# A change to a kernel

A Trainium2 kernel in Tile. Each change is traced through the code before it is run; then its result is given, and at the end why.

## The inputs

From the reference program:

~~~python
D_MODEL = 2048
BATCH = 1
SEQ = 512
DEPTH = 2
CHUNK = 64
Q_BLOCK = 128
MIX_WIDTH = D_MODEL
DIFF_WIDTH = MIX_WIDTH // 2
MLA_WIDTH = MIX_WIDTH - DIFF_WIDTH
DIFF_HEAD_DIM = 64
DIFF_HEADS = DIFF_WIDTH // (2 * DIFF_HEAD_DIM)
MLA_V_DIM = 128
MLA_HEADS = MLA_WIDTH // MLA_V_DIM
MLA_NOPE = 128
MLA_ROPE = 64
MLA_Q_LORA = 512
MLA_KV_LORA = 256
ROPE_BASE = 10000.0
REL_BUCKETS = 32
REL_MAX_DIST = 128
N_BIAS_HEADS = 2 * DIFF_HEADS
EPS = 1e-6
NEG = -1e30
SPLIT_SIZES = (
    DIFF_HEADS * 2 * DIFF_HEAD_DIM,
    DIFF_HEADS * 2 * DIFF_HEAD_DIM,
    DIFF_HEADS * 2 * DIFF_HEAD_DIM,
    MLA_Q_LORA,
    MLA_KV_LORA,
    MLA_ROPE,
    MIX_WIDTH,
)
IN_WIDTH = sum(SPLIT_SIZES)
kernel_name = 'hybrid_diffattn_mla_chunk_causal'
_drawn_inputs = setup_inputs
def setup_inputs(seed: int = 0) -> dict:
    key = jax.random.key(seed)
    ks = jax.random.split(key, 12)
    def nrm(k, shape, s):
        return jax.random.normal(k, shape, jnp.float32) * s
    return {
        'x': nrm(ks[0], (BATCH, SEQ, D_MODEL), 1.0),
        'norm_g': 1.0 + nrm(ks[1], (DEPTH, D_MODEL), 0.02),
        'w_in': nrm(ks[2], (DEPTH, D_MODEL, IN_WIDTH), D_MODEL ** -0.5),
        'diff_lambda': nrm(ks[3], (DEPTH, 4, DIFF_HEAD_DIM), 0.1),
        'diff_subln_g': 1.0 + nrm(ks[4], (DEPTH, 2 * DIFF_HEAD_DIM), 0.02),
        'mla_q_norm_g': 1.0 + nrm(ks[5], (DEPTH, MLA_Q_LORA), 0.02),
        'mla_w_q_b': nrm(ks[6], (DEPTH, MLA_Q_LORA, MLA_HEADS * (MLA_NOPE + MLA_ROPE)), MLA_Q_LORA ** -0.5),
        'mla_kv_norm_g': 1.0 + nrm(ks[7], (DEPTH, MLA_KV_LORA), 0.02),
        'mla_w_kv_b': nrm(ks[8], (DEPTH, MLA_KV_LORA, MLA_HEADS * (MLA_NOPE + MLA_V_DIM)), MLA_KV_LORA ** -0.5),
        'w_out': nrm(ks[9], (DEPTH, MIX_WIDTH, D_MODEL), MIX_WIDTH ** -0.5),
        'rel_bias': nrm(ks[10], (REL_BUCKETS, N_BIAS_HEADS), 0.2),
        'final_norm_g': 1.0 + nrm(ks[11], (D_MODEL,), 0.02),
    }
def setup_inputs(seed=0):
    import zlib
    import numpy as np
    out = dict(_drawn_inputs(seed))
    spreads = {}
    factors = {'norm_g': 3.033,
     'diff_lambda': 3.33,
     'diff_subln_g': 6.784,
     'mla_q_norm_g': 8.0,
     'mla_kv_norm_g': 8.0,
     'final_norm_g': 2.907}
    for name, (base, spread) in spreads.items():
        noise = np.random.default_rng([zlib.crc32(name.encode()), seed]).standard_normal(out[name].shape)
        drawn = base * np.exp(spread * noise) if base else spread * noise
        out[name] = __import__('jax').numpy.asarray(drawn.astype(out[name].dtype))
    for name, factor in factors.items():
        out[name] = (out[name] * factor).astype(out[name].dtype)
    return out
~~~

## The kernel

This version passes the check below.

~~~python
import math
from contextlib import ExitStack
import numpy as np
import concourse.bass as bass
import concourse.tile as tile
from concourse import mybir
from concourse._compat import with_exitstack
from concourse.masks import make_identity
F32 = mybir.dt.float32
F32R = mybir.dt.float32r
AF = mybir.ActivationFunctionType
ALU = mybir.AluOpType
AX = mybir.AxisListType
P = 128
S = 512
NSB = S // P
D = 2048
KD = D // P
DEPTH = 2
CHUNK = 64
DH = 64
HEADS = 8
NOPE = 128
ROPE = 64
QL = 512
KVL = 256
QH = NOPE + ROPE
BUCKETS = 32
MAX_DIST = 128
MAPS = 16
EPS = 1e-6
NEG = -1e30
LOW = -3.0e38
NVEC = 640
O_DQ, O_DK, O_DV, O_CQ, O_CKV, O_GATE = 0, 1024, 2048, 3072, 3584, 3904
RAW, BUFS = 2, 4
DLAG = (0, 1, 2, 3, 5)
MLAG = (0, 2, 3, 4)
PACE = 1.365
SQ_DVE = (0, 2)
EDGE = ((11, 13, 19, 21), (17, 23, 25, 28))
MIX_NORM = (-0.11, 0.63)
MIX_DIFF = (0.08, 1.0)
MIX_LAST = (0.05, 0.95)
MIX_LAT = (0.09, 0.97)
MIX_QR = (0.4, 1.0)
MIX_MLA = ((0.0, 1.0), (0.03, 1.0), (0.03, 1.0), (0.0, 1.0))
@with_exitstack
def tile_hybrid_trunk(ctx, tc, x, norm_g, w_in, diff_lambda, diff_subln_g, mla_q_norm_g,
                      mla_w_q_b, mla_kv_norm_g, mla_w_kv_b, w_out, rel_bias, final_norm_g,
                      onehot, cos2, sin1, out):
    nc = tc.nc
    x = x[0]
    out = out[0]
    sp = nc.sync
    def pool(name, bufs, space=None):
        kw = {} if space is None else {"space": space}
        return ctx.enter_context(tc.tile_pool(name=name, bufs=bufs, **kw))
    const = pool("const", 1)
    big = pool("big", 16)
    rawp = pool("raw", RAW)
    whip = pool("whi", BUFS)
    wlop = pool("wlo", BUFS)
    vp = pool("v", 2)
    smp = pool("sm", 4)
    ptp = pool("pt", 2)
    bip = pool("bias", 2)
    tp = pool("tmp", 4)
    op = pool("o", 2)
    stp = pool("st", 14)
    keep = pool("keep", 4)
    krp = pool("kr", 1)
    klp = pool("kl", 2)
    pj = pool("pj", 4, bass.MemoryType.PSUM)
    at = pool("at", 4, bass.MemoryType.PSUM)
    dr = pool("dr", 1, bass.MemoryType.DRAM)
    def B(shape, dtype, name):
        return big.tile(shape, dtype, tag="B", name=name)
    def T(name, pl=None, tag="T"):
        return (pl or tp).tile([P, 512], F32, tag=tag, name=name)
    def stat(name):
        return stp.tile([P, 8], F32, tag="st", name=name)
    def bank(name):
        return at.tile([P, 512], F32, tag="at", name=name)
    def acopy(out, in_, scale=1.0):
        nc.scalar.activation(out, in_, AF.Copy, scale=scale)
    units = []
    def add_unit(srcs, nk, w):
        units.append((srcs, nk, w))
        return len(units) - 1
    def in_units(l, cols, nk):
        w = sum(c for _, c in cols)
        ids = []
        for k0 in range(0, KD, nk):
            n = min(nk, KD - k0)
            srcs, off = [], 0
            for c0, cw in cols:
                srcs.append((off, cw, w_in[l, k0 * P:(k0 + n) * P, c0:c0 + cw].rearrange("(k p) c -> p k c", p=P)))
                off += cw
            ids.append((add_unit(srcs, n, w), k0, n))
        return ids
    def out_units(l, c, kbase):
        ids = []
        for k0 in range(0, 8, 2):
            r0 = (kbase + k0) * P
            src = w_out[l, r0:r0 + 2 * P, c * 512:(c + 1) * 512].rearrange("(k p) c -> p k c", p=P)
            ids.append((add_unit([(0, 512, src)], 2, 512), k0, 2))
        return ids
    def qr_units(l):
        ids = []
        for k0 in range(0, 4, 2):
            srcs = []
            for h in range(HEADS):
                c0 = h * QH + NOPE
                srcs.append((h * ROPE, ROPE, mla_w_q_b[l, k0 * P:(k0 + 2) * P, c0:c0 + ROPE].rearrange("(k p) c -> p k c", p=P)))
            ids.append((add_unit(srcs, 2, 512), k0, 2))
        return ids
    def qn_units(l, j):
        srcs = []
        for t in range(2):
            c0 = (2 * j + t) * QH
            srcs.append((t * NOPE, NOPE, mla_w_q_b[l, :, c0:c0 + NOPE].rearrange("(k p) c -> p k c", p=P)))
        return [(add_unit(srcs, 4, 256), 0, 4)]
    def kv_units(l, j):
        src = mla_w_kv_b[l, :, j * 512:(j + 1) * 512].rearrange("(k p) c -> p k c", p=P)
        return [(add_unit([(0, 512, src)], 2, 512), 0, 2)]
    plan = []
    for l in range(DEPTH):
        g = {}
        g["CQ"] = in_units(l, [(O_CQ, QL)], 2)
        for i in range(4):
            if i:
                g["G", i - 1] = in_units(l, [(O_GATE + (i - 1) * 256, 256)], 4)
            g["V", i] = in_units(l, [(O_DV + i * 256, 256)], 4)
            g["QK", i] = in_units(l, [(O_DQ + i * 256, 256), (O_DK + i * 256, 256)], 2)
        g["G", 3] = in_units(l, [(O_GATE + 3 * 256, 256)], 4)
        for c in range(2):
            g["GM", c] = in_units(l, [(O_GATE + 1024 + c * 512, 512)], 2)
        g["CKV"] = in_units(l, [(O_CKV, KVL + ROPE)], 3)
        g["OD", 0] = out_units(l, 0, 0)
        g["QR"] = qr_units(l)
        for j in range(4):
            g["QN", j] = qn_units(l, j)
            g["KV", j] = kv_units(l, j)
            if j:
                g["OD", j] = out_units(l, j, 0)
        for c in range(4):
            g["OM", c] = out_units(l, c, 8)
        plan.append(g)
    ring = {"dma": 0, "split": 0, "done": 0, "cur": 0}
    raws, splits, aside = {}, {}, []
    def emit_dma():
        u = ring["dma"]
        srcs, nk, w = units[u]
        raw = rawp.tile([P, 1024], F32, tag="raw", name="raw")
        view = raw[:, :nk * w].rearrange("p (k w) -> p k w", w=w)
        for off, cw, src in srcs:
            sp.dma_start(out=view[:, :, off:off + cw], in_=src)
        raws[u] = raw
        ring["dma"] += 1
        for _ in range(min(2, len(aside))):
            aside.pop(0)()
    def emit_split():
        u = ring["split"]
        _, nk, w = units[u]
        n = nk * w
        raw = raws.pop(u)
        hi = whip.tile([P, 1024], F32R, tag="whi", name="whi")
        lo = wlop.tile([P, 1024], F32R, tag="wlo", name="wlo")
        nc.scalar.activation(hi[:, :n], raw[:, :n], AF.Copy)
        nc.vector.tensor_tensor(lo[:, :n], raw[:, :n], hi[:, :n].bitcast(F32), op=ALU.subtract)
        splits[u] = (hi[:, :n].rearrange("p (k w) -> p k w", w=w), lo[:, :n].rearrange("p (k w) -> p k w", w=w))
        ring["split"] += 1
    def pump(ahead=2):
        while (ring["split"] < len(units) and ring["split"] - ring["done"] < BUFS
               and ring["split"] <= ring["cur"] + ahead and ring["split"] < ring["dma"]):
            emit_split()
            if ring["dma"] < len(units):
                emit_dma()
    def touch(u, ahead=2):
        ring["cur"] = max(ring["cur"], u)
        pump(ahead)
        return splits[u]
    def finish(u):
        splits.pop(u)
        ring["done"] += 1
    def group(ids, nb, mm, evac, order=None, ahead=2, cost=4):
        banks = {}
        left = {u: nb for u, _, _ in ids}
        seen = dict.fromkeys(range(nb), 0)
        kt = ids[-1][1] + ids[-1][2]
        if order is None:
            order = [(i, b) for i in range(len(ids)) for b in range(nb)]
        def piece(i, b):
            u, k0, n = ids[i]
            hi, lo = touch(u, ahead)
            if b not in banks:
                banks[b] = pj.tile([P, 512], F32, tag="pj", name="pj")
            for k in range(n):
                mm(banks[b], b, hi, lo, k, k0 + k, seen[b] == 0, seen[b] == kt - 1)
                seen[b] += 1
            left[u] -= 1
            if left[u] == 0:
                finish(u)
            if seen[b] == kt:
                evac(b, banks.pop(b))
        return [(ids[i][2] * cost, lambda i=i, b=b: piece(i, b)) for i, b in order]
    def mm3(dst, w, xx, stat_w, first, last):
        (whi, wlo), (xhi, xlo) = w, xx
        if stat_w:
            trio = ((whi, xhi), (whi, xlo), (wlo, xhi))
        else:
            trio = ((xhi, whi), (xlo, whi), (xhi, wlo))
        for t, (a, b) in enumerate(trio):
            nc.tensor.matmul(dst, lhsT=a, rhs=b, start=first and t == 0, stop=last and t == 2)
    def mm_T(act):
        def mm(bk, b, hi, lo, k, kb, first, last):
            c = slice(b * P, (b + 1) * P)
            mm3(bk, (hi[:, k, c], lo[:, k, c]), act(kb), True, first, last)
        return mm
    def mm_S(act, w):
        def mm(bk, b, hi, lo, k, kb, first, last):
            c = slice(b * P, (b + 1) * P)
            ahi, alo = act(kb)
            mm3(bk[:, :w], (hi[:, k, :w], lo[:, k, :w]), (ahi[:, c], alo[:, c]), False, first, last)
        return mm
    later, credit = [], [0.0]
    def run_later(c):
        credit[0] = min(credit[0] + c, 16.0) if later else 0.0
        while later and credit[0] >= later[0][0] * PACE:
            w, it = later.pop(0)
            credit[0] -= w * PACE
            it()
    def flush_later():
        while later:
            later.pop(0)[1]()
    def mix(pieces, items, span=(0.0, 1.0)):
        total = sum(c for c, _ in pieces)
        share = total * (span[1] - span[0]) / max(1e-9, sum(c for c, _ in items))
        items, t, due = list(items), 0.0, total * span[0]
        for c, pc in pieces:
            pc()
            run_later(c)
            t += c
            while items and due + items[0][0] * share * 0.5 <= t:
                w, it = items.pop(0)
                due += w * share
                it()
        for _, it in items:
            it()
    def even(fns):
        return [(1, f) for f in fns]
    def mix_at(pieces, timed):
        timed = list(timed)
        for i, (c, pc) in enumerate(pieces):
            pc()
            run_later(c)
            while timed and timed[0][0] <= i + 1:
                timed.pop(0)[1]()
        return [(n - len(pieces), it) for n, it in timed]
    def pe_t(dst, src):
        nc.tensor.transpose(dst, src, ident)
    def rsqrt(dst, src, n, inv):
        nc.vector.tensor_scalar(out=src, in0=src, scalar1=inv, scalar2=EPS, op0=ALU.mult, op1=ALU.add)
        nc.gpsimd.tensor_tensor(dst, src, mhalf[:, :n], op=ALU.pow)
    with tc.manual_schedule():
        ident = const.tile([P, P], F32, name="ident")
        make_identity(nc, ident)
        mhalf = const.tile([P, 8], F32, name="mhalf")
        nc.gpsimd.memset(mhalf, -0.5)
        xs = {}
        def load_x(src, sb, c):
            if c not in xs:
                xs[c] = B([P, NSB, 512], F32, "xs")
            sp.dma_start(out=xs[c][:, sb, :], in_=src[sb * P:(sb + 1) * P, c * 512:(c + 1) * 512])
        for q in range(4):
            load_x(x, 0, q)
        gsrc = T("gsrc")[:46, :P]
        sp.dma_start(out=gsrc[0:32], in_=norm_g.rearrange("l (k p) -> (l k) p", p=P))
        sp.dma_start(out=gsrc[32:40], in_=mla_q_norm_g.rearrange("l (k p) -> (l k) p", p=P))
        sp.dma_start(out=gsrc[40:44], in_=mla_kv_norm_g.rearrange("l (k p) -> (l k) p", p=P))
        sp.dma_start(out=gsrc[44:46], in_=diff_subln_g)
        emit_dma()
        emit_dma()
        for q in range(4):
            load_x(x, 1, q)
        cosT = const.tile([P, NSB, ROPE], F32, name="cosT")
        sinT = const.tile([P, NSB, ROPE // 2], F32, name="sinT")
        dlam = B([P, DEPTH, 2, 2, DH], F32, "dlam")
        relo = big.tile([BUCKETS, NVEC + MAPS], F32, tag="B", name="oneh")
        oneh, relb = relo[:, :NVEC], relo[:, NVEC:]
        def load_small():
            sp.dma_start(out=relb, in_=rel_bias)
            sp.dma_start(out=oneh, in_=onehot)
            sp.dma_start(out=cosT, in_=cos2.rearrange("(b p) c -> p b c", p=P))
            sp.dma_start(out=sinT, in_=sin1.rearrange("(b p) c -> p b c", p=P))
            sp.dma_start(
                out=dlam.rearrange("p l a b d -> p (l a b d)"),
                in_=diff_lambda.rearrange("l a d -> (l a d)").unsqueeze(0).to_broadcast([P, DEPTH * 4 * DH]),
            )
        gcol = const.tile([P, 46], F32, name="gcol")
        gsub = const.tile([P, DEPTH], F32, name="gsub")
        def setup_gains():
            bk = bank("gbk")
            nc.tensor.transpose(bk[:, :46], gsrc, ident[:46, :46])
            nc.vector.tensor_copy(gcol, bk[:, :46])
            for l in range(DEPTH):
                lam_init = 0.8 - 0.6 * math.exp(-0.3 * l)
                nc.vector.tensor_scalar(out=gsub[:, l:l + 1], in0=gcol[:, 44 + l:45 + l], scalar1=1.0 - lam_init, scalar2=None, op0=ALU.mult)
        def g_norm(l, kb):
            return gcol[:, l * KD + kb:l * KD + kb + 1]
        def g_q(l, kb):
            return gcol[:, 32 + l * 4 + kb:33 + l * 4 + kb]
        def g_kv(l, kb):
            return gcol[:, 40 + l * 2 + kb:41 + l * 2 + kb]
        neglam = const.tile([P, DEPTH], F32, name="neglam")
        def setup_lambda():
            prod = T("lamprod")
            pv = prod[:, :DEPTH * 2 * DH].rearrange("p (l a d) -> p l a d", l=DEPTH, a=2)
            nc.vector.tensor_tensor(pv, dlam[:, :, :, 0, :], dlam[:, :, :, 1, :], op=ALU.mult)
            ls = stat("lams")
            nc.vector.tensor_reduce(out=ls[:, 0:4].rearrange("p (l a) -> p l a", l=DEPTH), in_=pv, op=ALU.add, axis=AX.X)
            nc.scalar.activation(ls[:, 0:4], ls[:, 0:4], AF.Exp)
            for l in range(DEPTH):
                lam_init = 0.8 - 0.6 * math.exp(-0.3 * l)
                nc.vector.scalar_tensor_tensor(
                    out=neglam[:, l:l + 1], in0=ls[:, 2 * l + 1:2 * l + 2], scalar=lam_init,
                    in1=ls[:, 2 * l:2 * l + 1], op0=ALU.subtract, op1=ALU.subtract)
        btab = dr.tile([MAPS, P, NVEC + 1], F32, name="btab")
        vecd = dr.tile([MAPS, NVEC], F32, name="vecd")
        def setup_bias():
            vec = big.tile([MAPS, NVEC], F32, tag="B", name="vec")
            for c0, cw in ((0, 512), (512, NVEC - 512)):
                bk = bank("bvec")
                nc.tensor.matmul(bk[:MAPS, :cw], lhsT=relb, rhs=oneh[:, c0:c0 + cw], start=True, stop=True)
                nc.vector.tensor_copy(vec[:, c0:c0 + cw], bk[:MAPS, :cw])
            sp.dma_start(out=vecd, in_=vec)
            for m in range(MAPS):
                aside.append(lambda m=m: sp.dma_start(out=btab[m, :, 0:NVEC],
                                                      in_=vecd[m].unsqueeze(0).to_broadcast([P, NVEC])))
        def load_bias(h):
            bt = bip.tile([P, 2, 512], F32, tag="bias", name="bt")
            sp.dma_start(out=bt, in_=bass.AP(
                tensor=btab.tensor, offset=btab.offset + 2 * h * P * (NVEC + 1) + P - 1,
                ap=[[NVEC, P], [P * (NVEC + 1), 2], [1, 512]]))
            nc.gpsimd.memset(bt[0:CHUNK, :, 512 - CHUNK:512], NEG)
            return bt
        hT = {}
        def sumsq(ss, col, src, on_dve=False):
            junk = T("junk")
            if on_dve:
                nc.vector.tensor_tensor_reduce(out=junk, in0=src, in1=src, op0=ALU.mult, op1=ALU.add,
                                               scale=1.0, scalar=0.0, accum_out=ss[:, col:col + 1])
            else:
                nc.scalar.activation(junk, src, AF.Square, accum_out=ss[:, col:col + 1])
        def norm_stats(ss):
            tot = stat("tot")
            nc.vector.tensor_reduce(out=tot[:, 0:1], in_=ss[:, 0:4], op=ALU.add, axis=AX.X)
            rs = stat("rs")
            rsqrt(rs[:, 0:1], tot[:, 0:1], 1, 1.0 / D)
            return rs
        def norm_items(l, sb, rs, part):
            bks = {}
            def a(q):
                if sb == 0:
                    hT[l, 0, q] = B([P, 4, S], F32R, "hThi")
                    hT[l, 1, q] = B([P, 4, S], F32R, "hTlo")
                xn = T("xn")
                acopy(xn, xs[q][:, sb, :], scale=rs["rs"][:, 0:1])
                bks[q] = bank("nT")
                for k in range(4):
                    pe_t(bks[q][:, k * P:(k + 1) * P], xn[:, k * P:(k + 1) * P])
                if sb == NSB - 1:
                    xs.pop(q)
            def hl(q):
                return tuple(hT[l, t, q][:, :, sb * P:(sb + 1) * P] for t in range(2))
            def b(q):
                bk = bks.pop(q)
                t = T("nt")
                bks[q] = t.rearrange("p (k s) -> p k s", k=4)
                g4 = gcol[:, l * KD + 4 * q:l * KD + 4 * q + 4].unsqueeze(2).to_broadcast([P, 4, P])
                nc.vector.tensor_tensor(bks[q], bk.rearrange("p (k s) -> p k s", k=4), g4, op=ALU.mult)
                acopy(hl(q)[0], bks[q])
            def c(q):
                hv, lv = hl(q)
                nc.vector.tensor_tensor(lv, bks.pop(q), hv.bitcast(F32), op=ALU.subtract)
            return [lambda f=f, q=q: f(2 * part + q) for f in (a, b, c) for q in range(2)]
        def act_h(l):
            return lambda kb: (hT[l, 0, kb // 4][:, kb % 4, :], hT[l, 1, kb // 4][:, kb % 4, :])
        def transpose_p(qb, st_):
            w = (qb + 1) * P
            bk = bank("pT")
            for kb in range(qb + 1):
                pe_t(bk[:, kb * P:(kb + 1) * P], st_["p"][:, kb * P:(kb + 1) * P])
            st_["pt"] = T("pt", ptp, "pt")
            acopy(st_["pt"][:, :w], bk[:, :w])
        def half(m):
            return slice(m * DH, (m + 1) * DH)
        def split_stack(bk, dst, scale=1.0):
            for m in range(2):
                acopy(dst[half(m), m, :], bk[half(m)], scale=scale)
            for m in range(2):
                nc.vector.scalar_tensor_tensor(
                    out=dst[half(1 - m), m, :], in0=bk[half(m)], scalar=scale, in1=dst[half(m), m, :].bitcast(F32),
                    op0=ALU.mult, op1=ALU.subtract)
        def mm_stack(dst, q, khi, klo, m, first):
            nc.tensor.matmul(dst, lhsT=q[:, m], rhs=khi, start=first, stop=False)
            nc.tensor.matmul(dst, lhsT=q[:, m], rhs=klo, start=False, stop=True)
        def diff_scores(l, hd, qb, bt, st_):
            w = (qb + 1) * P
            mx, sm = stat("mx"), stat("sum")
            s = []
            for m in range(2):
                bk = bank("sc")
                mm_stack(bk[:, :w], hd["qk"][:, 0, :, qb * P:(qb + 1) * P], hd["qk"][:, 1, m, :w], hd["kl"][:, m, :w], m, True)
                sm_t = T("s", smp, "sm")
                nc.vector.tensor_tensor_reduce(
                    out=sm_t[:, :w], in0=bk[:, :w], in1=bt[:, m, 512 - w:512], op0=ALU.add, op1=ALU.max,
                    scale=1.0, scalar=LOW, accum_out=mx[:, m:m + 1])
                s.append(sm_t)
            nc.vector.tensor_scalar(out=mx[:, 2:4], in0=mx[:, 0:2], scalar1=-1.0, scalar2=None, op0=ALU.mult)
            for m in range(2):
                nc.scalar.activation(s[m][:, :w], s[m][:, :w], AF.Exp, bias=mx[:, 2 + m:3 + m], accum_out=sm[:, m:m + 1])
            nc.vector.reciprocal(sm[:, 2:4], sm[:, 0:2])
            nc.vector.scalar_tensor_tensor(out=sm[:, 4:5], in0=sm[:, 3:4], scalar=neglam[:, l:l + 1], in1=sm[:, 0:1],
                                           op0=ALU.mult, op1=ALU.mult)
            nc.vector.scalar_tensor_tensor(out=s[0][:, :w], in0=s[1][:, :w], scalar=sm[:, 4:5], in1=s[0][:, :w],
                                           op0=ALU.mult, op1=ALU.add)
            st_["p"], st_["rc"] = s[0], sm[:, 2:3]
        def mla_scores(qk, par, j, rope, qb, st_):
            w = (qb + 1) * P
            scale = QH ** -0.5
            mx, sm = stat("mx"), stat("sum")
            bk = bank("sc")
            q = slice(qb * P, (qb + 1) * P)
            nc.tensor.matmul(bk[:, :w], lhsT=qk[:, par, q], rhs=qk[:, 2 + par, :w], start=True, stop=False)
            mm_stack(bk[:, :w], rope["q", j // 2][:, j % 2, :, q], rope["k"][:, 0, :w], rope["k"][:, 1, :w], par, False)
            nc.vector.memset(bk[0:CHUNK, w - CHUNK:w], NEG)
            nc.vector.tensor_reduce(out=mx[:, 0:1], in_=bk[:, :w], op=ALU.max, axis=AX.X)
            nc.vector.tensor_scalar(out=mx[:, 1:2], in0=mx[:, 0:1], scalar1=-scale, scalar2=None, op0=ALU.mult)
            s = T("s", smp, "sm")
            nc.scalar.activation(s[:, :w], bk[:, :w], AF.Exp, bias=mx[:, 1:2], scale=scale, accum_out=sm[:, 0:1])
            nc.vector.reciprocal(sm[:, 1:2], sm[:, 0:1])
            nc.vector.tensor_scalar(out=s[:, :w], in0=s[:, :w], scalar1=sm[:, 1:2], scalar2=None, op0=ALU.mult)
            st_["p"] = s
        def pipeline(slots, lag):
            steps = []
            for t in range(len(slots) + lag[-1]):
                fns = [slots[t - d][k] for k, d in enumerate(lag) if 0 <= t - d < len(slots) and k < len(slots[t - d])]
                if fns:
                    w = 2 + t % NSB if t < len(slots) else 2
                    steps += [(w / len(fns), f) for f in fns]
            return steps
        biases = {}
        def diff_items(l, i, qk, v, gate):
            slots = []
            for hp in range(2):
                h = 2 * i + hp
                o_ = {}
                for qb in range(NSB):
                    st_ = {}
                    def a(hp=hp, h=h, qb=qb, st_=st_, o_=o_):
                        if qb == 0:
                            if h not in biases:
                                biases[h] = load_bias(h)
                            o_["o"] = T("o", op, "o")
                            o_["ssq"] = stat("ssq")
                            o_["bt"] = biases.pop(h)
                        if qb == 1 and hp == 0:
                            biases[h + 1] = load_bias(h + 1)
                        diff_scores(l, qk[hp], qb, o_["bt"], st_)
                        if qb == NSB - 1:
                            qk.pop(hp)
                    def b(qb=qb, st_=st_):
                        transpose_p(qb, st_)
                    def c(hp=hp, qb=qb, o_=o_, st_=st_):
                        bk = bank("ov")
                        for kb in range(qb + 1):
                            nc.tensor.matmul(bk[:, :P], lhsT=st_["pt"][:, kb * P:(kb + 1) * P],
                                             rhs=v["t"][:, kb, hp * P:(hp + 1) * P], start=kb == 0, stop=kb == qb)
                        acopy(o_["o"][:, qb * P:(qb + 1) * P], bk[:, :P], scale=st_["rc"])
                        nc.scalar.activation(bk[:, :P], bk[:, :P], AF.Square, scale=st_["rc"],
                                             accum_out=o_["ssq"][:, qb:qb + 1])
                    slot = [a, b, c]
                    if qb == NSB - 1:
                        def d1(o_=o_):
                            rs = stat("ors")
                            rsqrt(rs[:, 0:4], o_["ssq"][:, 0:4], 4, 1.0 / (2 * DH))
                            o3 = o_["o"].rearrange("p (b d) -> p b d", b=NSB)
                            nc.vector.tensor_tensor(o3, o3, rs[:, 0:4].unsqueeze(2).to_broadcast([P, NSB, P]), op=ALU.mult)
                        def d2(h=h, o_=o_):
                            bk = bank("oT")
                            for b in range(NSB):
                                pe_t(bk[:, b * P:(b + 1) * P], o_["o"][:, b * P:(b + 1) * P])
                            y = gate(h)
                            nc.vector.scalar_tensor_tensor(out=y, in0=bk, scalar=gsub[:, l:l + 1], in1=y, op0=ALU.mult, op1=ALU.mult)
                        slot += [d1, d2]
                    slots.append(slot)
            return pipeline(slots, DLAG)
        def mla_items(l, j, qk, v, gate, rope):
            slots = []
            for hp in range(2):
                h = 2 * j + hp
                o_ = {}
                for qb in range(NSB):
                    st_ = {}
                    def a(hp=hp, qb=qb, st_=st_):
                        mla_scores(qk["t"], hp, j, rope, qb, st_)
                        if hp == 1 and qb == NSB - 1:
                            qk.pop("t")
                            if j % 2:
                                rope.pop(("q", j // 2))
                    def b(qb=qb, st_=st_):
                        transpose_p(qb, st_)
                    def c(hp=hp, qb=qb, o_=o_, st_=st_):
                        if qb == 0:
                            o_["bk"] = bank("oT")
                        for kb in range(qb + 1):
                            nc.tensor.matmul(o_["bk"][:, qb * P:(qb + 1) * P], lhsT=v["t"][:, kb, hp * P:(hp + 1) * P],
                                             rhs=st_["pt"][:, kb * P:(kb + 1) * P], start=kb == 0, stop=kb == qb)
                    slot = [a, b, c]
                    if qb == NSB - 1:
                        def d(h=h, o_=o_):
                            y = gate(h)
                            nc.vector.tensor_tensor(y, o_.pop("bk"), y, op=ALU.mult)
                        slot.append(d)
                    slots.append(slot)
            return pipeline(slots, MLAG)
        def split_pair(src, dst):
            acopy(dst[:, 0], src)
            nc.vector.tensor_tensor(dst[:, 1], src, dst[:, 0].bitcast(F32), op=ALU.subtract)
        x1 = dr.tile([S, D], F32, name="x1")
        boundary = []
        for l in range(DEPTH):
            g = plan[l]
            ah = act_h(l)
            cqr, ckr = {}, {}
            def evac_cq(b, bk, cqr=cqr):
                if "t" not in cqr:
                    cqr["t"] = B([P, NSB, QL], F32, "cq")
                (nc.vector.tensor_copy if b % 2 else acopy)(cqr["t"][:, b, :], bk)
            def evac_ckv(b, bk, ckr=ckr):
                if "t" not in ckr:
                    ckr["t"] = B([P, NSB, KVL + ROPE], F32, "ckv")
                (nc.vector.tensor_copy if b % 2 else acopy)(ckr["t"][:, b, :], bk[:, :KVL + ROPE])
            nu = len(g["CQ"])
            if l == 0:
                order = [(i, b) for b in range(NSB) for i in range(4)]
                order += [(i, b) for i in range(4, nu) for b in range(NSB)]
                pieces = group(g["CQ"], NSB, mm_S(ah, QL), evac_cq, order, ahead=1)
                def first_stats(sb, rs):
                    ss = stat("ss")
                    for q in range(4):
                        sumsq(ss, q, xs[q][:, sb, :], q in SQ_DVE)
                    rs["rs"] = norm_stats(ss)
                rss = [{} for _ in range(NSB)]
                first_stats(0, rss[0])
                items = norm_items(0, 0, rss[0], 0)
                items[2:2] = [lambda: touch(g["CQ"][0][0], 0), lambda: [load_x(x, 2, q) for q in range(4)]]
                items.insert(0, setup_gains)
                for it in items:
                    it()
                first_stats(1, rss[1])
                items = [lambda: [load_x(x, 3, q) for q in range(4)], load_small]
                for sb in range(1, NSB):
                    items += norm_items(0, sb, rss[sb], 0)
                    if sb + 1 < NSB:
                        items.insert(-2, lambda sb=sb: first_stats(sb + 1, rss[sb + 1]))
                items = even(items)
                for sb in range(NSB):
                    items += [(0.8, it) for it in norm_items(0, sb, rss[sb], 1)]
                items += even([setup_lambda, setup_bias])
                mix(pieces, items, MIX_NORM)
            else:
                order = [(i, b) for pr in ((0, 1), (2, 3)) for i in range(4) for b in pr]
                order += [(i, b) for i in range(4, nu) for b in range(NSB)]
                pieces = group(g["CQ"], NSB, mm_S(ah, QL), evac_cq, order)
                mix_at(pieces, boundary)
            gates = {}
            waiting = {}
            def gate_page(h, gates=gates):
                t = gates.get(h // 4)
                if t is None:
                    t = gates[h // 4] = B([P, 4, S], F32, "gate")
                return t[:, h % 4, :]
            def gate_y(h, gate_page=gate_page, waiting=waiting):
                while waiting.get(h):
                    later.pop(0)[1]()
                return gate_page(h)
            def evac_gate(h0, gate_page=gate_page, waiting=waiting):
                def evac(b, bk):
                    while len(later) > 9:
                        later.pop(0)[1]()
                    pg = gate_page(h0 + b)
                    e = T("ge")
                    nc.scalar.activation(e, bk, AF.Exp, scale=-1.0)
                    acopy(pg, bk)
                    waiting[h0 + b] = 3
                    def recip(c):
                        waiting[h0 + b] -= 1
                        nc.vector.tensor_scalar(out=e[:, c], in0=e[:, c], scalar1=1.0, scalar2=None, op0=ALU.add)
                        nc.vector.reciprocal(e[:, c], e[:, c])
                    def mul():
                        waiting[h0 + b] -= 1
                        nc.vector.tensor_tensor(pg, pg, e, op=ALU.mult)
                    later.extend([(11, lambda: recip(slice(0, 256))), (11, lambda: recip(slice(256, 512))), (4, mul)])
                return evac
            pend = []
            for i in range(4):
                qk, v = {}, {}
                def evac_qk(b, bk, qk=qk):
                    if b < 2:
                        qk[b] = {"qk": B([P, 2, 2, S], F32R, "qk")}
                        split_stack(bk, qk[b]["qk"][:, 0], DH ** -0.5)
                        return
                    hd = qk[b - 2]
                    hd["kl"] = klp.tile([P, 2, S], F32R, tag="kl", name="kl")
                    k = hd["qk"][:, 1]
                    for m in range(2):
                        acopy(k[half(m), m], bk[half(m)])
                    for m in range(2):
                        acopy(k[half(1 - m), m], bk[half(m)])
                        for n in (m, 1 - m):
                            nc.vector.tensor_tensor(hd["kl"][half(n), m], bk[half(m)], k[half(m), m].bitcast(F32), op=ALU.subtract)
                def evac_v(b, bk, v=v):
                    if "t" not in v:
                        v["t"] = vp.tile([P, NSB, 256], F32, tag="v", name="v")
                    (nc.vector.tensor_copy if b % 2 else acopy)(v["t"][:, b, :], bk[:, :256])
                pieces = []
                if i:
                    pieces += group(g["G", i - 1], 2, mm_T(ah), evac_gate(2 * i - 2))
                pieces += group(g["V", i], NSB, mm_S(ah, 256), evac_v, cost=2)
                pieces += group(g["QK", i], 4, mm_T(ah), evac_qk)
                mix(pieces, pend, MIX_DIFF)
                pend = diff_items(l, i, qk, v, gate_y)
            yd, ym = {}, {}
            def split_y(j, y, h0, gates=gates):
                def item():
                    y[j] = B([P, 2, 2, S], F32R, "yhl")
                    h = h0 + 2 * j
                    split_pair(gates[h // 4][:, h % 4:h % 4 + 2, :], y[j])
                return item
            pieces = group(g["G", 3], 2, mm_T(ah), evac_gate(6))
            for c in range(2):
                pieces += group(g["GM", c], 4, mm_T(ah), evac_gate(8 + 4 * c))
            pieces += group(g["CKV"], NSB, mm_S(ah, KVL + ROPE), evac_ckv, cost=2.6)
            pend += [(2, split_y(0, yd, 0)), (2, split_y(1, yd, 0))]
            mix(pieces, pend, MIX_LAST)
            flush_later()
            gates.pop(0)
            split_y(2, yd, 0)()
            split_y(3, yd, 0)()
            gates.pop(1)
            def load_xc(c, src=x if l == 0 else x1):
                for sb in range(NSB):
                    load_x(src, sb, c)
            load_xc(0)
            def act_y(y):
                return lambda kb: (y[kb // 2][:, 0, kb % 2, :], y[kb // 2][:, 1, kb % 2, :])
            def evac_acc(c):
                def evac(b, bk):
                    a = xs[c][:, b, :]
                    nc.vector.tensor_tensor(a, bk, a, op=ALU.add)
                return evac
            rope, cT = {}, {}
            def lat_stats(l=l, cT=cT, cqr=cqr, ckr=ckr):
                ss = stat("css")
                for sb in range(NSB):
                    sumsq(ss, sb, cqr["t"][:, sb, :])
                    junk = T("junk")
                    nc.scalar.activation(junk[:, :KVL], ckr["t"][:, sb, :KVL], AF.Square, accum_out=ss[:, 4 + sb:5 + sb])
                rs = stat("crs")
                nc.vector.tensor_scalar(out=ss[:, 0:4], in0=ss[:, 0:4], scalar1=1.0 / QL, scalar2=EPS, op0=ALU.mult, op1=ALU.add)
                nc.vector.tensor_scalar(out=ss[:, 4:8], in0=ss[:, 4:8], scalar1=1.0 / KVL, scalar2=EPS, op0=ALU.mult, op1=ALU.add)
                nc.gpsimd.tensor_tensor(rs, ss, mhalf, op=ALU.pow)
                cT["rs"] = rs
                kr4 = ckr["t"][:, :, KVL:KVL + ROPE]
                a, bb, o2 = T("ra"), T("rb"), T("ro")
                a3 = a[:, :NSB * ROPE].rearrange("p (b c) -> p b c", b=NSB)
                b3 = bb[:, :NSB * ROPE].rearrange("p (b c) -> p b c", b=NSB)
                o4 = o2.rearrange("p (b t c) -> p b t c", b=NSB, t=2)
                hf = ROPE // 2
                nc.vector.tensor_tensor(a3, kr4, cosT, op=ALU.mult)
                nc.vector.tensor_tensor(b3[:, :, 0:hf], kr4[:, :, hf:], sinT, op=ALU.mult)
                nc.vector.tensor_tensor(b3[:, :, hf:], kr4[:, :, 0:hf], sinT, op=ALU.mult)
                for t in range(2):
                    nc.vector.tensor_tensor(o4[:, :, t, 0:hf], a3[:, :, 0:hf], b3[:, :, 0:hf], op=ALU.subtract)
                    nc.vector.tensor_tensor(o4[:, :, t, hf:], a3[:, :, hf:], b3[:, :, hf:], op=ALU.add)
                cT["kr"] = o2
            def lat_scale(sb, cT=cT, cqr=cqr, ckr=ckr):
                acopy(cqr["t"][:, sb, :], cqr["t"][:, sb, :], scale=cT["rs"][:, sb:sb + 1])
                kv = ckr["t"][:, sb, :KVL]
                nc.vector.tensor_scalar(out=kv, in0=kv, scalar1=cT["rs"][:, 4 + sb:5 + sb], scalar2=None, op0=ALU.mult)
            def lat_kr(cT=cT, rope=rope):
                bk = bank("krT")
                for sb in range(NSB):
                    pe_t(bk[:, sb * P:(sb + 1) * P], cT["kr"][:, sb * P:(sb + 1) * P])
                rope["k"] = krp.tile([P, 2, S], F32R, tag="kr", name="krT")
                acopy(rope["k"][:, 0], bk)
                nc.vector.tensor_tensor(rope["k"][:, 1], bk, rope["k"][:, 0].bitcast(F32), op=ALU.subtract)
            def lat_T(r, l=l, cT=cT, cqr=cqr, ckr=ckr):
                bk = bank("cT")
                src = cqr["t"] if r < 4 else ckr["t"]
                rr = r % 4
                for sb in range(NSB):
                    pe_t(bk[:, sb * P:(sb + 1) * P], src[:, sb, rr * P:(rr + 1) * P])
                if r == 0:
                    cT["q", 0] = B([P, 4, S], F32R, "cqhi")
                    cT["q", 1] = B([P, 4, S], F32R, "cqlo")
                if r == 4:
                    cT["kv"] = B([P, 2, 2, S], F32R, "ckvhl")
                hi = cT["q", 0][:, rr, :] if r < 4 else cT["kv"][:, 0, rr, :]
                lo = cT["q", 1][:, rr, :] if r < 4 else cT["kv"][:, 1, rr, :]
                gg = g_q(l, rr) if r < 4 else g_kv(l, rr)
                acopy(hi, bk, scale=gg)
                nc.vector.scalar_tensor_tensor(out=lo, in0=bk, scalar=gg, in1=hi.bitcast(F32), op0=ALU.mult, op1=ALU.subtract)
            items = [lat_stats] + [lambda sb=sb: lat_scale(sb) for sb in range(NSB)]
            items += [lat_kr] + [lambda r=r: lat_T(r) for r in range(6)]
            mix(group(g["OD", 0], NSB, mm_S(act_y(yd), 512), evac_acc(0)), even(items), MIX_LAT)
            load_xc(1)
            cqr.clear()
            ckr.clear()
            act_cq = lambda kb, cT=cT: (cT["q", 0][:, kb, :], cT["q", 1][:, kb, :])
            act_kv = lambda kb, cT=cT: (cT["kv"][:, 0, kb, :], cT["kv"][:, 1, kb, :])
            qrr = {}
            def evac_qr(b, bk, qrr=qrr):
                if "t" not in qrr:
                    qrr["t"] = B([P, NSB, S], F32, "qrr")
                hf = ROPE // 2
                dst = qrr["t"][:, b, :].rearrange("p (h t c) -> p h t c", h=HEADS, t=2)
                src = bk.rearrange("p (h t c) -> p h t c", h=HEADS, t=2)
                a, bb = T("ra"), T("rb")
                av = a.rearrange("p (h c) -> p h c", h=HEADS)
                a4 = a.rearrange("p (h t c) -> p h t c", h=HEADS, t=2)
                b4 = bb.rearrange("p (h t c) -> p h t c", h=HEADS, t=2)
                cb = cosT[:, b, :].unsqueeze(1).to_broadcast([P, HEADS, ROPE])
                sb_ = sinT[:, b, :].unsqueeze(1).to_broadcast([P, HEADS, hf])
                nc.vector.tensor_tensor(av, bk.rearrange("p (h c) -> p h c", h=HEADS), cb, op=ALU.mult)
                nc.vector.tensor_tensor(b4[:, :, 0, :], src[:, :, 1, :], sb_, op=ALU.mult)
                nc.vector.tensor_tensor(b4[:, :, 1, :], src[:, :, 0, :], sb_, op=ALU.mult)
                nc.vector.tensor_tensor(dst[:, :, 0, :], a4[:, :, 0, :], b4[:, :, 0, :], op=ALU.subtract)
                nc.vector.tensor_tensor(dst[:, :, 1, :], a4[:, :, 1, :], b4[:, :, 1, :], op=ALU.add)
            def qr_T(pair, qrr=qrr, rope=rope):
                bk = bank("qrT")
                for sb in range(NSB):
                    pe_t(bk[:, sb * P:(sb + 1) * P], qrr["t"][:, sb, pair * P:(pair + 1) * P])
                if pair % 2 == 0:
                    rope["q", pair // 2] = B([P, 2, 2, S], F32R, "qrT")
                split_stack(bk, rope["q", pair // 2][:, pair % 2])
                if pair == 3:
                    qrr.clear()
            mix(group(g["QR"], NSB, mm_S(act_cq, 512), evac_qr), [])
            def mla_proj(j, qk, v):
                def evac_qn(b, bk):
                    if "t" not in qk:
                        qk["t"] = B([P, 4, S], F32, "qkm")
                    (nc.vector.tensor_copy if b % 2 else acopy)(qk["t"][:, b, :], bk)
                def mm_kv(bk, b, hi, lo, k, kb, first, last):
                    c = slice(b * 256, b * 256 + NOPE)
                    mm3(bk, (hi[:, k, c], lo[:, k, c]), act_kv(kb), True, first, last)
                def evac_kn(b, bk):
                    (nc.vector.tensor_copy if b % 2 else acopy)(qk["t"][:, 2 + b, :], bk)
                pieces = group(g["QN", j], 2, mm_T(act_cq), evac_qn)
                (u, _, _), = g["KV", j]
                banks = {}
                def kv_piece(b):
                    hi, lo = touch(u)
                    if b < 2:
                        bk = pj.tile([P, 512], F32, tag="pj", name="pj")
                        for k in range(2):
                            mm_kv(bk, b, hi, lo, k, k, k == 0, k == 1)
                        evac_kn(b, bk)
                        return
                    sb = b - 2
                    if sb % 2 == 0:
                        banks[0] = pj.tile([P, 512], F32, tag="pj", name="pj")
                    bk = banks[0][:, (sb % 2) * 256:(sb % 2) * 256 + 256].rearrange("p (h c) -> p h c", h=2)
                    for k in range(2):
                        ahi, alo = act_kv(k)
                        c = slice(sb * P, (sb + 1) * P)
                        w = tuple(t[:, k, :].rearrange("p (h c) -> p h c", h=2)[:, :, NOPE:] for t in (hi, lo))
                        mm3(bk, w, (ahi[:, c], alo[:, c]), False, k == 0, k == 1)
                    if sb == 3:
                        finish(u)
                    if "t" not in v:
                        v["t"] = vp.tile([P, NSB, 256], F32, tag="v", name="vm")
                    if sb % 2 == 1:
                        src = banks[0].rearrange("p (b c) -> p b c", b=2)
                        (nc.vector.tensor_copy if sb == 1 else acopy)(v["t"][:, sb - 1:sb + 1, :], src)
                return pieces + [(8 if b < 2 else 4, lambda b=b: kv_piece(b)) for b in range(6)]
            def out_pieces(key, y, evac, ahead=2):
                return group(g[key], NSB, mm_S(act_y(y), 512), evac, ahead=ahead)
            qkv = [({}, {}) for _ in range(4)]
            mix(mla_proj(0, *qkv[0]), even([lambda p=p: qr_T(p) for p in range(4)]), MIX_QR)
            gm = lambda h, gate_y=gate_y: gate_y(8 + h)
            pend = mla_items(l, 0, *qkv[0], gm, rope)
            for j in range(1, 4):
                pieces = mla_proj(j, *qkv[j]) + out_pieces(("OD", j), yd, evac_acc(j))
                if j == 3:
                    load_xc(3)
                    mix(pieces[:16], pend, MIX_MLA[2])
                    tail = pieces[16:]
                elif j == 2:
                    mix(pieces[:-8], pend, MIX_MLA[1])
                    load_xc(2)
                    mix(pieces[-8:], [])
                else:
                    mix(pieces, pend, MIX_MLA[0])
                pend = mla_items(l, j, *qkv[j], gm, rope)
            ss_acc, fg = {}, {}
            if l + 1 == DEPTH:
                fg["t"] = B([P, D], F32, "fg")
                sp.dma_start(out=fg["t"], in_=final_norm_g.unsqueeze(0).to_broadcast([P, D]))
            def evac_om(c, l=l, ss_acc=ss_acc, fg=fg):
                def evac(b, bk):
                    a = xs[c][:, b, :]
                    nc.vector.tensor_tensor(a, bk, a, op=ALU.add)
                    if c == 0:
                        ss_acc[b] = keep.tile([P, 8], F32, tag="ssx", name="ssx")
                    sumsq(ss_acc[b], c, a)
                    if l + 1 < DEPTH:
                        if b == NSB - 1:
                            sp.dma_start(out=x1[:, c * 512:(c + 1) * 512].rearrange("(b p) c -> p b c", p=P), in_=xs[c])
                    else:
                        nc.vector.tensor_tensor(a, a, fg["t"][:, c * 512:(c + 1) * 512], op=ALU.mult)
                return evac
            om0 = out_pieces(("OM", 0), ym, evac_om(0))
            for j in range(3):
                pend.insert(3 * j, (0.5, split_y(j, ym, 8)))
            mix(tail + om0[:8], pend, MIX_MLA[3])
            mix(om0[8:10], even([split_y(3, ym, 8)]))
            mix(om0[10:], [])
            for c in (1, 2):
                mix(out_pieces(("OM", c), ym, evac_om(c), 3), [])
            gates.clear()
            rss = [{} for _ in range(NSB)]
            def stats(sb, l=l, ss_acc=ss_acc, rss=rss):
                rss[sb]["rs"] = norm_stats(ss_acc[sb])
            if l + 1 < DEPTH:
                order = [(i, b) for pr in ((0, 1), (2, 3)) for i in range(4) for b in pr]
                pieces = group(g["OM", 3], NSB, mm_S(act_y(ym), 512), evac_om(3), order)
                timed = []
                for sb in range(NSB):
                    timed.append((7 + sb % 2 + 8 * (sb // 2), lambda sb=sb: stats(sb)))
                for part in range(2):
                    for sb in range(NSB):
                        timed += [(EDGE[part][sb] + n // 3, it) for n, it in enumerate(norm_items(l + 1, sb, rss[sb], part))]
                timed.sort(key=lambda z: z[0])
                boundary = mix_at(pieces, timed)
            else:
                order = [(i, b) for i in range(4) for b in (0, 1)] + [(i, b) for b in (2, 3) for i in range(4)]
                pieces = group(g["OM", 3], NSB, mm_S(act_y(ym), 512), evac_om(3), order, ahead=3)
                def final(sb, rss=rss):
                    for q in range(4):
                        c = slice(q * 512, (q + 1) * 512)
                        v = xs[q][:, sb, :]
                        rs = rss[sb]["rs"][:, 0:1]
                        if q % 2:
                            acopy(v, v, scale=rs)
                        else:
                            nc.vector.tensor_scalar(out=v, in0=v, scalar1=rs, scalar2=None, op0=ALU.mult)
                        sp.dma_start(out=out[sb * P:(sb + 1) * P, c], in_=v)
                timed = []
                for sb in range(NSB):
                    t = max(4 * sb + 4, 7 + sb)
                    timed.append((t, lambda sb=sb: stats(sb)))
                    timed.append((t + 2, lambda sb=sb: final(sb)))
                for _, it in mix_at(pieces, sorted(timed, key=lambda z: z[0])):
                    it()
def bucket_table():
    rel = np.arange(NVEC) - (S - 1)
    nb = BUCKETS // 2
    exact = nb // 2
    n = np.abs(rel)
    nf = np.maximum(n, 1).astype(np.float32)
    ratio = np.log(nf / np.float32(exact)) / np.float32(math.log(MAX_DIST / exact)) * np.float32(nb - exact)
    large = np.minimum(exact + ratio.astype(np.int32), nb - 1)
    bucket = (rel > 0) * nb + np.where(n < exact, n, large)
    return (np.arange(BUCKETS)[:, None] == bucket[None, :]).astype(np.float32)
def rope_tables():
    pos = np.arange(S, dtype=np.float32)
    inv = np.float32(10000.0) ** (-np.arange(0, ROPE, 2, dtype=np.float32) / np.float32(ROPE))
    ang = pos[:, None] * inv.astype(np.float32)[None, :]
    cos, sin = np.cos(ang).astype(np.float32), np.sin(ang).astype(np.float32)
    return np.concatenate([cos, cos], axis=1), sin
_INS = ['x', 'norm_g', 'w_in', 'diff_lambda', 'diff_subln_g', 'mla_q_norm_g', 'mla_w_q_b',
        'mla_kv_norm_g', 'mla_w_kv_b', 'w_out', 'rel_bias', 'final_norm_g']
def kernel(**inputs):
    import concourse.bacc as bacc
    from concourse.bass_utils import run_bass_kernel_spmd as run
    nc = bacc.Bacc("TRN2", target_bir_lowering=False, num_devices=1, dynamic_dma_scratch_size=1024)
    arrays = {f"in_{n}": np.ascontiguousarray(inputs[n]) for n in _INS}
    arrays["c_onehot"] = bucket_table()
    arrays["c_cos"], arrays["c_sin"] = rope_tables()
    args = [nc.dram_tensor(n, a.shape, mybir.dt.from_np(a.dtype), kind="ExternalInput").ap() for n, a in arrays.items()]
    shape = inputs["x"].shape
    args.append(nc.dram_tensor("out_0", shape, F32, kind="ExternalOutput").ap())
    with tile.TileContext(nc) as tc:
        tile_hybrid_trunk(tc, *args)
    r = run(nc, [arrays], core_ids=[0])
    return np.asarray(r.results[0]["out_0"])
~~~

## The check

Each version is built for the chip and then run in the instruction-level simulator with its race detector on. The run must end, and the outputs must be finite and agree with the reference within bounds. A version can fail by a data race, a semaphore race, a deadlock, NaN or inf, wrong values, a read of memory that it has not written, or a refusal by the build. The simulator fills memory that was never written with NaN and refuses most reads of bytes that still belong to an earlier tile. Tile gives a tile its slot at its first write; tiles of one tag take their slots in the order in which the code first writes them, while other ready work may be reordered; a deadlock over slots is found when the kernel is built. The race detector takes semaphore waits and drains, with what follows from them, as order. Queue order serves between TensorE's matmuls and transposes, except in the row-tile case below; on another engine it does not order a compute instruction's write after an earlier compute instruction's read, whatever the distance. It also counts as data races, when nothing orders them, two engines on one PSUM bank and 32-partition quadrant, reads included; two matmuls from different row tiles of one tiling mode into one bank and quadrant; and two Pool instructions in which different Q7 cores both read or both write the same 16 partitions, the cores being counted from each operand's start partition. A wait on an engine's compute instruction covers its earlier compute instructions. Most reads of SBUF or PSUM bytes last written under another tensor's name are refused, padding included.

## Change 1, to the kernel above

~~~diff
--- before.py
+++ after.py
@@ -39,7 +39,7 @@
 PACE = 1.365
 SQ_DVE = (0, 2)
 EDGE = ((11, 13, 19, 21), (17, 23, 25, 28))
-MIX_NORM = (-0.11, 0.63)
+MIX_NORM = (-0.03, 0.46)
 MIX_DIFF = (0.08, 1.0)
 MIX_LAST = (0.05, 0.95)
 MIX_LAT = (0.09, 0.97)
@@ -160,7 +160,7 @@
         ring["dma"] += 1
         for _ in range(min(2, len(aside))):
             aside.pop(0)()
-    def emit_split():
+    def emit_split(hold=None):
         u = ring["split"]
         _, nk, w = units[u]
         n = nk * w
@@ -168,7 +168,12 @@
         hi = whip.tile([P, 1024], F32R, tag="whi", name="whi")
         lo = wlop.tile([P, 1024], F32R, tag="wlo", name="wlo")
         nc.scalar.activation(hi[:, :n], raw[:, :n], AF.Copy)
-        nc.vector.tensor_tensor(lo[:, :n], raw[:, :n], hi[:, :n].bitcast(F32), op=ALU.subtract)
+        def low():
+            nc.vector.tensor_tensor(lo[:, :n], raw[:, :n], hi[:, :n].bitcast(F32), op=ALU.subtract)
+        if hold is None:
+            low()
+        else:
+            hold.append(low)
         splits[u] = (hi[:, :n].rearrange("p (k w) -> p k w", w=w), lo[:, :n].rearrange("p (k w) -> p k w", w=w))
         ring["split"] += 1
     def pump(ahead=2):
@@ -555,18 +560,43 @@
                     rs["rs"] = norm_stats(ss)
                 rss = [{} for _ in range(NSB)]
                 first_stats(0, rss[0])
-                items = norm_items(0, 0, rss[0], 0)
-                items[2:2] = [lambda: touch(g["CQ"][0][0], 0), lambda: [load_x(x, 2, q) for q in range(4)]]
-                items.insert(0, setup_gains)
-                for it in items:
-                    it()
+                setup_gains()
+                held = []
+                halves = [norm_items(0, sb, rss[sb], 0) for sb in range(NSB)]
+                def do(items):
+                    for it in items:
+                        it()
+                def nxt(n):
+                    do(pc for _, pc in pieces[:n])
+                    del pieces[:n]
+                do(halves[0][:2])
+                emit_split()
+                emit_dma()
+                emit_split(held)
+                do(halves[0][2:])
+                do(held)
+                for q in range(4):
+                    load_x(x, 2, q)
+                emit_dma()
+                nxt(1)
                 first_stats(1, rss[1])
-                items = [lambda: [load_x(x, 3, q) for q in range(4)], load_small]
-                for sb in range(1, NSB):
-                    items += norm_items(0, sb, rss[sb], 0)
-                    if sb + 1 < NSB:
-                        items.insert(-2, lambda sb=sb: first_stats(sb + 1, rss[sb + 1]))
-                items = even(items)
+                for q in range(4):
+                    load_x(x, 3, q)
+                nxt(1)
+                do(halves[1][:2])
+                first_stats(2, rss[2])
+                nxt(1)
+                do(halves[1][2:])
+                load_small()
+                do(halves[2][:2])
+                nxt(2)
+                first_stats(3, rss[3])
+                do(halves[2][2:])
+                nxt(2)
+                do(halves[3][:2])
+                nxt(2)
+                do(halves[3][2:])
+                items = []
                 for sb in range(NSB):
                     items += [(0.8, it) for it in norm_items(0, sb, rss[sb], 1)]
                 items += even([setup_lambda, setup_bias])
~~~

### Trace

1. The hunks in order.
- `MIX_NORM` goes from (-0.11, 0.63) to (-0.03, 0.46). It is used only by the layer-0 `mix` of the CQ group.
- `emit_split(hold=None)` can append the VectorE subtract that writes `lo` (tag "wlo", reading "raw" and "whi") to a list. `splits[u]` and `ring["split"]` still advance at once.
- The layer-0 prologue is now written by hand. It calls `setup_gains`, the part-0 `norm_items` of all four row blocks, two explicit `emit_split`, two `emit_dma`, the x loads and `load_small`, and runs nine CQ pieces through `nxt`. Tags touched are "T", "st", "at", "pj", "B", "raw", "whi" and "wlo". The part-1 items, `setup_lambda` and `setup_bias` stay in `mix`.

2. Python scoping. Does `del pieces[:n]` inside `nxt` make `pieces` local? It is a subscript deletion, so the enclosing list is mutated. The generator `pc for _, pc in pieces[:n]` evaluates its slice when created and is consumed before the `del`. `nxt` is called only while `pieces` is the CQ list. In `low`, the names `raw`, `hi`, `lo`, `n` are locals of one `emit_split` call, so a later call cannot rebind them. `rss[sb]` is a dict read inside `a`, so building `halves` before the statistics exist is harmless.

3. The deferred low half. At entry dma=2 and split=0, with units 0 and 1 in the two raw slots. `emit_split()` takes unit 0 (split=1). `emit_dma()` brings unit 2 into unit 0's raw slot, whose two readers are already issued. `emit_split(held)` takes unit 1: `hi` is written, `lo` is not (split=2). Could anything take unit 1's raw slot or read its `lo` before `low` runs? Only `do(halves[0][2:])` stands between, and it uses "T", "B" and the `at` banks. Then `do(held)` issues the subtract, and only afterwards does `emit_dma()` load unit 3 into that slot. No other "wlo" tile is first written between, so the tag order also holds. The first reader of unit 1's `lo` is piece (1,0), issued later.

4. Ring state through the nine pieces, ahead=1. The order is (0,0),(1,0),(2,0),(3,0),(0,1),(1,1),(2,1),(3,1),(0,2).
- (0,0): cur=0, and split 2 <= 1 is false. `splits[0]` exists.
- (1,0): cur=1, and 2 <= 2 holds, so unit 2 is split and unit 4 is loaded behind it.
- (2,0): cur=2, so unit 3 is split and unit 5 is loaded; split=4.
- (3,0) to (0,2): 4-0 < 4 is false, so no split occurs. The needed units 0 to 3 are present.

The four `whi`/`wlo` slots are full. Unit 4 comes at (1,3), after (0,3) calls `finish(0)`; all matmuls reading unit 0 are issued by then, so the slot wait points backwards.

5. Are the hT columns written before each piece? Units 0 to 3 use kb 0..7, which is q=0,1, the part-0 pages. Pieces of b=0 follow all of `halves[0]`. Piece (0,1) is in the first `nxt(2)`, after `do(halves[1][2:])`. (1,1),(2,1),(3,1) follow too. (0,2) is in the last `nxt(2)`, after `do(halves[2][2:])`. The remaining (1,2) onward start after `do(halves[3][2:])`, so all b=2 and b=3 pieces of units 0 to 3 are covered.

6. The remaining mix is the tightest count. 23 pieces of cost 8 give total 184. Items weigh 24*0.8+2 = 21.2, so share = 184*0.49/21.2 = 4.253 and a norm item takes 3.402. Due starts at -5.52. Item k is issued after piece n when 3.402k - 3.819 <= 8n. Piece (4,0) comes after n=7: k <= 17.6, so items 0..17 are issued, covering row blocks 0, 1 and 2. Piece (4,3) comes after n=10: k <= 24.6, so items 0..23 are all issued. Every part-1 column is therefore written before its matmul, with a margin of several items for (4,0) and of none short for (4,3).

7. x tiles. `a` pops `xs[q]` at sb=3. `first_stats(3)` reads all four `xs` and stands before `do(halves[3][:2])`. Part 0 pops q=0,1 and part 1 pops q=2,3. Block 2 is loaded before `first_stats(2)` and block 3 before `first_stats(3)`; block 1 was loaded at the start. Each `first_stats(sb)` also precedes `halves[sb][:2]`, so `rs["rs"]` exists.

8. Slots.
- "at" (4): a `[:2]` slice holds two banks until its `[2:]`, and no two row blocks are open together.
- "T" (4): `gsrc` is freed by `setup_gains`. The xn tiles end with their transposes, and the two `nt` tiles live from b to c with nothing between. Junk tiles from `first_stats(2)` find released slots.
- "st" (14): three per `first_stats` is 12, plus `lams` is 13.
- "pj" (4): banks b=0..3 open in turn, four at most.
- "B" (16): 4 xs, 8 hT, `relo`, `dlam` make 14; q=0,1 of xs are released before `cq` and `vec` come, so at most 16 even without that.

Each allocation waits only on instructions issued earlier.

9. Queue deadlock. SyncE order is raw2 (after split 0), x block 2, raw3 (after `low` of unit 1), x block 3, raw4, raw5, then the small loads. Split 0 needs raw0, queued well ahead. No issued instruction depends on a later one, so no cycle is formed on any queue.

10. Setup consumers. `setup_lambda` is due after n=10 (78.3 <= 80) and `setup_bias` after n=11 (82.5 <= 88), both after `load_small`. The sixteen `aside` copies leave two per `emit_dma`. Eight loads are needed, while the first `load_bias` waits until after the V and QK groups, which are twelve units. `gcol` is written before any b.

11. Engine hazards. Moved ScalarE, VectorE and TensorE operations keep their operands. The Trainium skill (PSUM) states that two engines on one bank and quadrant collide; the transposes use `at` banks and the accumulations `pj` banks, and the evacuations read their own tile. A CQ bank opened with `start` holds one group only. Waits come from tracked tile accesses, with no manual semaphores in the diff. Arithmetic is unchanged, so values stay equal.

12. Weighing: no fault appeared. The riskiest new access is the read of unit 1's `lo` by piece (1,0) and the reuse of its raw slot by unit 3. `do(held)`, placed before the second `emit_dma()` and before `nxt(1)`, closes both. The retuned span passes its count at (4,3). The forecast is a pass.

Verdict before the run: it passes the check (chance of passing: 93 in 100).

### Result

The version passed the check. It also gave the right result on a Trainium2 chip.

## Why change 1 passed

A near version read memory that it had not written, or went out of bounds:

~~~text
RuntimeError: Attempt to read data for sbuf tensor hTlo_402 (id: 83) accessed memory that's uninitialized
~~~

From that version to this one:

~~~diff
--- before.py
+++ after.py
@@ -40,5 +40,5 @@
 SQ_DVE = (0, 2)
 EDGE = ((11, 13, 19, 21), (17, 23, 25, 28))
-MIX_NORM = (0.0, 0.55)
+MIX_NORM = (-0.03, 0.46)
 MIX_DIFF = (0.08, 1.0)
 MIX_LAST = (0.05, 0.95)
~~~

The easiest place to break is layer 0's `mix`, whose span, together with the item weights and piece costs, decides whether the part-1 norm items are issued before the CQ pieces that read their columns. Nothing else enforces that order.

After nine pieces run by `nxt`, 23 remain at cost 8, total 184. The items weigh 24 × 0.8 + 2 = 21.2. Piece (4,3) is the eleventh of the 23, so ten pieces precede it and t = 80. It reads q=2, row block 3, whose `hTlo` columns come from item 22 (counting from 0), the `c` function.

With `MIX_NORM = (-0.03, 0.46)` the share is 4.253 and item 22 falls due at 3.402 × 22 − 3.819 = 71.0, already met after nine pieces.

With (0.0, 0.55) the share is 4.774 and item k is due at 3.819k + 1.909. Item 20, the `b` that writes hi, is due at 78.3 and is issued. Item 22 is due at 85.9 and is not. Piece (4,3) then reads `xhi` written and `xlo` unwritten, which fits the message naming `hTlo`. The message does not name the reading piece, so (4,3) is the likely one. The rule comes from the code and the message: a read issued ahead of its writer has no writer to wait for.

The trace in hindsight. The forecast was right. Step 6 decided it: recounted, its share 4.253, the 17.6 and 24.6 bounds and the issue of all of items 0..23 before (4,3) hold. Step 12 ranks the held subtract as "The riskiest new access"; the near version's run points instead to the span count, which step 6 had closed and step 12 mentions second. The need at (4,3) is item 22, and it is met one piece early, a margin that step 6 does not state. The result settles the doubts over the deferred `low`, the slots of "T", "B" and "at", and the queue order. No step rested on left-out lines or a guess.

To carry over. When a tuned span or weight decides where producer items fall among consumer pieces, recount for each piece which item writes its operand, low half included, and compare that item's due point with the cost issued before the piece.
